# A change to a kernel

A Trainium2 kernel in raw Bass. Each change is traced through the code before it is run; then its result is given, and at the end why.

## The inputs

From the reference program:

~~~python
D_MODEL = 1024
BATCH = 1
SEQ = 256
DEPTH = 2
N_A_LAYERS = DEPTH // 2
N_B_LAYERS = DEPTH - N_A_LAYERS
D_FF = 2816
CHUNK = 128
GMLP_HALF = 2 * D_MODEL
GMLP_GROUPS = 16
GMLP_GROUP_DIM = GMLP_HALF // GMLP_GROUPS
N_HEADS = 8
QK_NOPE = 128
QK_ROPE = 64
V_DIM = 128
KV_RANK = 256
Q_RANK = 512
Q_BLOCK = 128
ROPE_THETA = 10000.0
RMS_EPS = 1e-6
LN_EPS = 1e-5
NEG_INF = -1e30
DEPTH_2 = 1
RET_HEADS = 4
RET_DK = 64
RET_DV = 128
RET_QK = RET_HEADS * RET_DK
RET_V = RET_HEADS * RET_DV
FOX_HEADS = 8
FOX_DH = 64
FOX_W = FOX_HEADS * FOX_DH
D_FF_2 = -(-8 * D_MODEL // (3 * 256)) * 256
ROPE_BASE = 10000.0
EPS = 1e-6
IN_SIZES = (RET_QK, RET_QK, RET_V, RET_V, FOX_W, FOX_W, FOX_W, FOX_HEADS, D_MODEL, D_MODEL)
IN_COLS = sum(IN_SIZES)
_drawn_inputs = setup_inputs
def setup_inputs(seed=0):
    out = dict(first_inputs(seed))
    for name, value in second_inputs(seed + 1).items():
        if name != "x":
            out[name + "_2"] = value
    return out
def setup_inputs(seed=0):
    import zlib
    import numpy as np
    out = dict(_drawn_inputs(seed))
    spreads = {}
    factors = {'ffn_post_g': 3.545,
     'mix_pre_g': 2.775,
     'gmlp_ln_g': 6.568,
     'gmlp_ln_b': 6.641,
     'gmlp_b_s': 4.179,
     'kv_norm_g': 4.416,
     'kv_a_norm_g': 4.601,
     'mla_q_norm_g': 8.0,
     'g_mix_2': 6.411,
     'g_ret_norm_2': 8.0,
     'g_fox_q_2': 8.0,
     'g_fox_k_2': 8.0,
     'g_ffn_2': 7.154}
    for name, (base, spread) in spreads.items():
        noise = np.random.default_rng([zlib.crc32(name.encode()), seed]).standard_normal(out[name].shape)
        drawn = base * np.exp(spread * noise) if base else spread * noise
        out[name] = __import__('jax').numpy.asarray(drawn.astype(out[name].dtype))
    for name, factor in factors.items():
        out[name] = (out[name] * factor).astype(out[name].dtype)
    return out
~~~

## The kernel

This version passes the check below. Parts that the changes do not touch are left out, as marked.

~~~python
from contextlib import ExitStack
import math
import numpy as np
import concourse.bass as bass
from concourse import mybir
ALU = mybir.AluOpType
ACT = mybir.ActivationFunctionType
AX_X = mybir.AxisListType.X
F32 = mybir.dt.float32
F32R = mybir.dt.float32r
I32 = mybir.dt.int32
P = 128
BANK = 512
SLOTS = 6
# ... lines 15 to 47 left out
def build(nc, a, out):
    S, D = a["x"].shape[1:]
    TT = S // P
# ... lines 51 to 69 left out
    Z_QR, Z_KR, Z_VR, Z_GT, Z_QF, Z_KF, Z_VF, Z_F, Z_AR, Z_AF = 0, 256, 512, 1024, 1536, 2048, 2560, 3072, 3080, 4104
# ... lines 71 to 73 left out
    with ctx:
# ... lines 75 to 77 left out
        def sem(name):
            if name not in sems:
                sems[name] = ctx.enter_context(nc.semaphore(name))
            return sems[name]
# ... lines 82 to 90 left out
        gpost = sb("gpost", [P, 2, D])
# ... lines 92 to 139 left out
        gfox = gpost
# ... lines 141 to 213 left out
        slot_used = [sem(f"slot_used{i}") for i in range(SLOTS)]
# ... lines 215 to 220 left out
        RET_O = [4, 5, 0, 1]
        FOX_O = [2, 3, 4, 5]
# ... lines 223 to 226 left out
        def _(sp):
            use = [0] * SLOTS
            def take(s):
                use[s] += 1
                return use[s] - 1
# ... lines 232 to 238 left out
            def gate_up(s, n, gate, up, col):
                load(s, n, (pair(s)[:, :, 0:FT], gate[:, 2 * s:2 * s + 2, bass.ds(col, FT)]),
                     (pair(s)[:, :, FT:2 * FT], up[:, 2 * s:2 * s + 2, bass.ds(col, FT)]))
            def rows(s, n, w, c):
                wc = w[:, bass.ds(c, 1), :].rearrange("p c n -> p (c n)")
                load(s, n, (raw[:, s, 0:512], wc[:, 0:512]), (raw[:, s, 512:1024], wc[:, 512:1024]))
            def chunked(w):
                return w.rearrange("(c p) n -> p c n", p=P)
            def ffn_first(w_gate, w_up):
                gate, up = chunked(w_gate), chunked(w_up)
                for s in range(4):
                    gate_up(s, take(s), gate, up, 0)
            def ffn_rest(w_gate, w_up, w_down, between=()):
                gate, up, down = chunked(w_gate), chunked(w_up), chunked(w_down)
                for f in range(2):
                    rows(4 + f, take(4 + f), down, f)
                base = [n - 1 for n in use]
                parts = len(between) + 1
                for part in range(parts):
                    with sp.Fori(1 + part * (NF - 1) // parts, 1 + (part + 1) * (NF - 1) // parts) as j:
                        for s in range(4):
                            gate_up(s, j + base[s], gate, up, j * FT)
                        for f in range(2):
                            rows(4 + f, j + base[4 + f], down, j * 2 + f)
# ... lines 263 to 279 left out
            def all_rows(slots, w):
                for c, s in enumerate(slots):
                    rows(s, take(s), w, c)
# ... lines 283 to 294 left out
            def load_post(g):
# ... lines 296 to 298 left out
                sp.dma_start(gpost[:, k % 2, :], g.partition_broadcast(P)).then_inc(sem(f"gpost_in{k % 2}"), 16)
# ... lines 300 to 305 left out
            def load_constants():
                sp.dma_start(mask[:], a["c_mask"]).then_inc(sem("mask_in"), 16)
                sp.dma_start(cos2[:], a["c_cos"].rearrange("(t p) d -> p t d", p=P)).then_inc(sem("rope2_in"), 16)
                sp.dma_start(sin2[:], a["c_sin"].rearrange("(t p) d -> p t d", p=P)).then_inc(sem("rope2_in"), 16)
                sp.dma_start(bfor[:], a["b_forget_2"][0].partition_broadcast(P)).then_inc(sem("bfor_in"), 16)
            def load_ln(dst, src, half):
                cut = slice(half * HALF // 2, (half + 1) * HALF // 2)
                sp.dma_start(dst[:, cut], src[0, cut].partition_broadcast(P)).then_inc(sem("ln_in"), 16)
            ffn_rest(a["ffn_w_gate"][0, 0], a["ffn_w_up"][0, 0], a["ffn_w_down"][0, 0],
                     (lambda: load_ln(ln_g, a["gmlp_ln_g"], 0), lambda: load_post(a["ffn_post_g"][0, 0]),
                      lambda: load_ln(ln_g, a["gmlp_ln_g"], 1), lambda: load_ws(0), lambda: load_ws(1)))
            w_in = chunked(a["gmlp_w_in"][0])
            wide(w_in, HALF, 2)
            load_ln(ln_b, a["gmlp_ln_b"], 0)
            wide(w_in, HALF + UNIT, 2)
            load_ln(ln_b, a["gmlp_ln_b"], 1)
            wide(w_in, 0, 2)
            load_post(a["mix_post_g"][0])
            wide(w_in, UNIT, 2)
            load_constants()
            all_rows(W_OUT, chunked(a["gmlp_w_out"][0]))
            ffn(a["ffn_w_gate"][0, 1], a["ffn_w_up"][0, 1], a["ffn_w_down"][0, 1],
                (lambda: load_post(a["ffn_post_g"][0, 1]), lambda: load_post(a["ffn_post_g"][1, 0])))
            dkv = chunked(a["w_dkv"])
            for c, s in enumerate(DKV):
                load(s, take(s), (pair(s)[:, 0, 0:R_KV + ROPE], dkv[:, 2 * c, :]),
                     (pair(s)[:, 1, 0:R_KV + ROPE], dkv[:, 2 * c + 1, :]))
            ukv = chunked(a["w_ukv"])
            def ukv_unit(i):
                s = UKV[i]
                w = ukv[:, i % 2, (i // 2) * UNIT:(i // 2 + 1) * UNIT]
                load(s, take(s), (raw[:, s, 0:512], w[:, 0:512]), (raw[:, s, 512:1024], w[:, 512:1024]))
            ukv_unit(0)
            ukv_unit(1)
            ffn_first(a["ffn_w_gate"][1, 0], a["ffn_w_up"][1, 0])
            ukv_unit(2)
            ukv_unit(3)
            ffn_rest(a["ffn_w_gate"][1, 0], a["ffn_w_up"][1, 0], a["ffn_w_down"][1, 0],
                     (lambda: load_post(a["mix_post_g"][1]),))
            dq = chunked(a["mla_w_dq"][0])
            for s in DQ:
                tile512(s, take(s), dq, 0)
            uq = chunked(a["mla_w_uq"][0])
            for i, s in enumerate(UQ):
                w = uq[:, i % 4, (i // 4) * 768:(i // 4 + 1) * 768]
                load(s, take(s), (raw[:, s, 0:384], w[:, 0:384]), (raw[:, s, 384:768], w[:, 384:768]))
            all_rows(WO, chunked(a["mla_w_o"][0]))
            ffn(a["ffn_w_gate"][1, 1], a["ffn_w_up"][1, 1], a["ffn_w_down"][1, 1],
                (lambda: load_post(a["ffn_post_g"][1, 1]),))
            w_in2 = chunked(a["w_in_2"][0])
            for s in range(4):
                tile512(s, take(s), w_in2, 0)
            s = 4
            load(s, take(s), (raw[:, s, 0:32].rearrange("p (c n) -> p c n", c=4), w_in2[:, 0:4, Z_F:Z_F + 8]),
                 (raw[:, s, 32:64].rearrange("p (c n) -> p c n", c=4), w_in2[:, 4:8, Z_F:Z_F + 8]))
            wide(w_in2, BANK, 5)
            sp.wait_ge(sem("h_new"), 24)
            for qk, g in ((0, a["g_fox_q_2"]), (1, a["g_fox_k_2"])):
                for head in range(H):
                    sp.dma_start(gfox[:, 0, qk * 512 + head * 64:qk * 512 + head * 64 + 64],
                                 g[0].partition_broadcast(P)).then_inc(sem("gfox_in"), 16)
            sp.dma_start(upto, a["c_upto"]).then_inc(sem("cum_c_in"), 16)
            sp.dma_start(ones, a["c_ones"]).then_inc(sem("cum_c_in"), 16)
            wide(w_in2, Z_AR, 4)
# ... lines 370 to 378 stand in the diff
                for half in range(2):
                    sp.wait_ge(sem("h_new"), 29 + 2 * t + half)
                    cut = slice(half * BANK, (half + 1) * BANK)
                    sp.dma_start(out[0, t * P:(t + 1) * P, cut], h[:, t, cut]).then_inc(sem("out_done"), 16)
            sp.wait_ge(sem("out_done"), 16 * 2 * TT)
        @block.gpsimd
        def _(pool):
            own = [0]
            def step(ins):
                own[0] += 1
                ins.then_inc(sem("pool_own"), 1)
                pool.wait_ge(sem("pool_own"), own[0])
            step(nc.gpsimd.memset(half_neg[:], -0.5))
            for name, n, scale, eps, signals, halves in roots:
                if name == "post_ffn000":
                    pool.wait_ge(sem("ws_in"), 32)
                    nc.gpsimd.affine_select(out=ws_sb, in_=ws_sb, compare_op=ALU.is_ge, fill=0.0, base=0,
                                            pattern=[[0, GROUPS], [-1, P]], channel_multiplier=1
                                            ).then_inc(sem("ws_masked"), 1)
                pool.wait_ge(*sums(name, signals))
                total = st("s_" + name)[:, 0:n]
                if halves == 2:
                    step(nc.gpsimd.tensor_tensor(total, total, st("s_" + name)[:, 1:2], ALU.add))
                step(nc.gpsimd.tensor_scalar(total, total, scale, eps, ALU.mult, ALU.add))
                nc.gpsimd.tensor_tensor(st("r_" + name), total, half_neg[:, 0:n],
                                        ALU.pow).then_inc(sem("root_ready"), 1)
                if name == "ln":
                    pool.wait_ge(sem("ln_in"), 64)
                    for t in range(TT):
                        pool.wait_ge(sem("v_normed"), t + 1)
                        step(nc.gpsimd.tensor_tensor(v_sb[:, t, :], v_sb[:, t, :], ln_g, ALU.mult))
                        nc.gpsimd.tensor_tensor(v_sb[:, t, :], v_sb[:, t, :], ln_b, ALU.add
                                                ).then_inc(sem("v_ready"), 1)
        @block.scalar
        def _(act):
            use = [0] * SLOTS
            seen = {}
            own = [0]
            def count(name, by=1):
                seen[name] = seen.get(name, 0) + by
                return seen[name]
            def high(s, n, gain=None, width=None, each=None):
                act.wait_ge(raw_in[s], n * 32 + 32)
                if not (isinstance(n, int) and n == 0):
                    act.wait_ge(slot_used[s], n)
                if gain is not None:
                    for c in range(2):
                        cut, k = slice(c * BANK, c * BANK + (width or BANK)), gain_col[gain] + 2 * s + c
                        ins = nc.scalar.activation(whi[:, s, cut], raw[:, s, cut], ACT.Copy, scale=gcol[:, k:k + 1])
                elif each is not None:
                    ins = nc.scalar.activation(whi[:, s, 0:width], raw[:, s, 0:width], ACT.Copy, scale=gcol[:, each:each + 1])
                else:
                    ins = nc.scalar.copy(whi[:, s, 0:width or UNIT], raw[:, s, 0:width or UNIT])
                ins.then_inc(hi_done[s], 1)
            def take(s):
                use[s] += 1
                return use[s] - 1
            def highs(slots, gain=None, width=None):
                for s in slots:
                    high(s, take(s), gain, width)
            def following(gain=None, width=None):
                return lambda s: high(s, take(s), gain, width)
            def gated_tile(t, pre):
                nc.scalar.activation(hid[:, t, :], ps[:, 4 + t, 0:FT], ACT.Silu, scale=st(f"r_{pre}{t}")
# ... lines 443 to 445 left out
            def ffn_first(name, pre):
# ... lines 447 to 453 left out
                act.wait_ge(slot_used[3], use[3])
                gated_tile(1, pre)
                more(3)
            def ffn_rest(name, pre, then=None):
# ... lines 458 to 466 left out
                with act.Fori(1, NF - 1) as j:
                    for s in range(3):
                        high(s, j + base[s], name)
                    act.wait_ge(slot_used[3], j + base[3])
# ... lines 471 to 480 left out
                highs([4])
                turned_tile(0)
                highs([5])
                last = slot_used[3], use[3]
# ... lines 485 to 493 left out
            def latest(s):
                return slot_used[s], use[s]
# ... lines 496 to 547 left out
            def wide(pairs, gain, root, func, dst, then, opening, between=None, before_last=None):
                base = list(use)
                def tile(i, par, more, first=False):
# ... lines 551 to 561 left out
                    act.wait_ge(slot_used[3], i * 2 + (base[3] + par))
# ... lines 563 to 589 left out
            highs([0, 1, 2, 3], "ffn00")
# ... lines 591 to 594 left out
            highs([4, 5])
# ... lines 596 to 609 left out
            highs([4, 5])
            for r in range(GROUPS // 2):
# ... lines 612 to 614 left out
                if r >= 2 and r < 7:
                    highs(W_OUT[2 * r + 2:2 * r + 4])
            done = latest(W_OUT[-1])
            after_rows("post_mix0", "pre_ffn01", done, following("ffn01"))
            highs([4, 5])
# ... lines 620 to 623 left out
            def ukv_high(i):
                high(UKV[i], take(UKV[i]), width=UNIT, each=gain_col["kva"] + i % 2)
# ... lines 626 to 651 left out
            for half in range(2):
# ... lines 653 to 656 left out
                if half == 0:
                    highs([4, 5])
# ... lines 659 to 662 left out
            def uq_high(i):
                high(UQ[i], take(UQ[i]), width=768, each=gain_col["q"] + i % 4)
# ... lines 665 to 686 left out
            def queries_out(half):
                act.wait_ge(slot_used[UQ[4 * half + 3]], q_uses[half])
# ... lines 689 to 694 left out
                act.wait_ge(sem("qrt_full"), r + 1)
                nc.scalar.copy(qrt[:, 2 * r:2 * r + 2, :].rearrange("p c n -> p (c n)"), ps[:, 0, :]
                               ).then_inc(sem("qrt_ready"), 1)
            queries_turned(0)
            uq_high(6)
            uq_high(7)
            def exponentials(kind, scale, probs, turned_probs, sums_of, after=None):
                for i in range(H + 1):
                    if i < H:
                        act.wait_ge(sem(kind + "_max_ready"), i + 1)
                        for t in range(TT):
                            blk = probs[:, i % 3, 0:P] if t == 0 else probs[:, i % 3, P:3 * P]
                            ins = nc.scalar.activation(blk, blk, ACT.Exp, bias=st(f"{kind}_nmax{i}", TT)[:, t:t + 1],
                                                       scale=scale, accum_out=sums_of(i, t))
                        ins.then_inc(sem(kind + "_exp_done"), 1)
                    if i >= 1:
                        act.wait_ge(sem(kind + "_pt_full"), i)
                        nc.scalar.copy(turned_probs[:, (i - 1) % 2, :], ps[:, 6, 0:3 * P]
                                       ).then_inc(sem(kind + "_pt_ready"), 1)
                        if after:
                            after(i - 1)
            def outputs_high(i):
                act.wait_ge(sem("flip_full"), count("flip_full"))
                nc.scalar.copy(kthi[:, i:i + 2, :].rearrange("p c n -> p (c n)"), ps[:, 7, :]
                               ).then_inc(sem("flip_high"), 1)
            def between_heads(i):
                if i == 1:
                    queries_out(1)
                    queries_turned(1)
                if i in (2, 3, 4):
                    highs(WO[2 * i - 4:2 * i - 2])
                if i in (2, 4, 6):
                    outputs_high(i - 2)
                if i == H - 1:
                    highs(WO[6:8])
            exponentials("mla", MLA_SCALE, p_sb, pt_sb, lambda i, t: st(f"mla_sum{i % 2}", TT)[:, t:t + 1], between_heads)
            outputs_high(H - 2)
            done = latest(WO[-1])
            after_rows("post_mix1", "pre_ffn11", done, following("ffn11"))
            highs([4, 5])
            ffn_first("ffn11", "pre_ffn11")
            ffn_rest("ffn11", "pre_ffn11", following("mix2"))
            after_ffn("post_ffn11", "pre_mix2", latest(5))
            act.wait_ge(sem("f_gained"), 1)
            highs([4], width=64)
            f_done = latest(4)
            wide(3, "mix2", "pre_mix2", ACT.Copy, lambda t, c: z[:, t, bass.ds(c, BANK)], following("mix2"), True)
            act.wait_ge(*f_done)
            for t in range(TT):
                ins = nc.scalar.activation(z[:, t, Z_F:Z_F + 8], ps[:, t, 0:8], ACT.Copy, scale=st(f"r_pre_mix2{t}"))
            ins.then_inc(sem("f_ready"), 1)
            act.wait_ge(sem("logf_x"), 1)
            nc.scalar.activation(logf[:, 1, :], logf[:, 1, :], ACT.Exp, scale=-1.0).then_inc(sem("logf_e"), 1)
            act.wait_ge(sem("logf_e"), 1)
            nc.scalar.activation(logf[:, 1, :], logf[:, 1, :], ACT.Ln, bias=1.0).then_inc(sem("logf_l"), 1)
            def retention_turned():
                for r in range(2):
                    act.wait_ge(sem("rqk_full"), r + 1)
                    nc.scalar.copy(turned[:, 2 * r:2 * r + 2, :].rearrange("p c n -> p (c n)"), ps[:, 2 + r, :]
                                   ).then_inc(sem("rqk_ready"), 1)
                act.wait_ge(sem("wide_read"), 2 + 8 + 6)
                for t in range(TT):
                    ins = nc.scalar.activation(z[:, t, Z_GT:Z_GT + 512], z[:, t, Z_GT:Z_GT + 512], ACT.Silu)
# ... lines 758 to 770 stand in the diff
            exponentials("fox", 1.0, p2_sb, pt2_sb, lambda i, t: st("fox_sums", TT * H)[:, t * H + i:t * H + i + 1],
                         between_heads)
            flip_high(0, 6)
            flip_high(1, 7)
            highs(OUT2[0:4])
            count("tile0_done")
            flip_high(0, 4)
            flip_high(0, 5, 4)
            flip_high(1, 6)
            flip_high(1, 7, 4)
            highs(OUT2[4:6])
            highs(OUT2[6:8])
            after_rows(None, "pre_ffn2", None, following("ffn2"))
            highs([4, 5])
            ffn_first("ffn2", "pre_ffn2")
            ffn_rest("ffn2", "pre_ffn2")
        @block.vector
        def _(dve):
            use = [0] * SLOTS
            seen = {}
            own = [0]
            def count(name, by=1):
                seen[name] = seen.get(name, 0) + by
                return seen[name]
            def mark(ins):
                own[0] += 1
                ins.then_inc(sem("dve_own"), 1)
            def settle():
                dve.wait_ge(sem("dve_own"), own[0])
            def f32(x):
                return x.bitcast(F32)
            def low(s, n, gain=None, width=None, each=None):
                dve.wait_ge(hi_done[s], n + 1)
                if gain is not None:
                    for c in range(2):
                        cut, k = slice(c * BANK, c * BANK + (width or BANK)), gain_col[gain] + 2 * s + c
                        ins = nc.vector.scalar_tensor_tensor(out=wlo[:, s, cut], in0=raw[:, s, cut], scalar=gcol[:, k:k + 1],
                                                             in1=f32(whi[:, s, cut]), op0=ALU.mult, op1=ALU.subtract)
                elif each is not None:
                    ins = nc.vector.scalar_tensor_tensor(out=wlo[:, s, 0:width], in0=raw[:, s, 0:width],
                                                         scalar=gcol[:, each:each + 1], in1=f32(whi[:, s, 0:width]),
                                                         op0=ALU.mult, op1=ALU.subtract)
                else:
                    w = slice(0, width or UNIT)
                    ins = nc.vector.tensor_tensor(wlo[:, s, w], raw[:, s, w], f32(whi[:, s, w]), ALU.subtract)
                ins.then_inc(lo_done[s], 1)
            def take(s):
                use[s] += 1
                return use[s] - 1
            def lows(slots, gain=None, width=None):
                for s in slots:
                    low(s, take(s), gain, width)
            def following(gain=None, width=None):
                return lambda s: low(s, take(s), gain, width)
            def gated_tile(t, pre, n):
                dve.wait_ge(sem("silu_done"), n)
                nc.vector.scalar_tensor_tensor(out=hid[:, t, :], in0=ps[:, 4 + t, FT:2 * FT], scalar=st(f"r_{pre}{t}"),
                                               in1=hid[:, t, :], op0=ALU.mult, op1=ALU.mult
                                               ).then_inc(sem("hid_ready"), 1)
            def ffn_first(name, pre):
                more = following(name)
                count("tile0_done")
                gated_tile(0, pre, count("silu_done"))
                for s in range(3):
# ... lines 835 to 837 left out
            def ffn_rest(name, pre, then=None):
# ... lines 839 to 864 left out
                lows([4])
                turned_tile(0)
                lows([5])
# ... lines 868 to 877 left out
            def latest(s):
                return slot_used[s], use[s]
            def acc_gained(k, t, half):
# ... lines 881 to 883 left out
                ins = nc.vector.tensor_tensor(fg[:, t, cut], ps[:, 2 * t + half, :], gpost[:, k % 2, cut], ALU.mult)
                if half:
                    ins.then_inc(sem("acc_read"), 1)
                else:
                    mark(ins)
            def renew(name, t):
# ... lines 890 to 892 left out
                for half in range(2):
                    cut = slice(half * BANK, (half + 1) * BANK)
                    nc.vector.scalar_tensor_tensor(out=h[:, t, cut], in0=fg[:, t, cut], scalar=st(f"r_{name}{t}"),
                                                   in1=h[:, t, cut], op0=ALU.mult, op1=ALU.add).then_inc(sem("h_new"), 1)
# ... lines 897 to 952 left out
            def wide(pairs, gain, then):
# ... lines 954 to 960 left out
                for s in range(4):
                    low(s, take(s), gain)
# ... lines 963 to 966 left out
            def rotate(dst, x, cos, sin, heads, tmp):
# ... lines 968 to 972 left out
                mark(nc.vector.tensor_tensor(t0, x1, c, ALU.mult))
                mark(nc.vector.tensor_tensor(t1, x2, s, ALU.mult))
                settle()
                mark(nc.vector.tensor_tensor(dst[:, :, 0:RH], t0, t1, ALU.subtract))
                settle()
                mark(nc.vector.tensor_tensor(t0, x2, c, ALU.mult))
                mark(nc.vector.tensor_tensor(t1, x1, s, ALU.mult))
                settle()
                mark(nc.vector.tensor_tensor(dst[:, :, RH:2 * RH], t0, t1, ALU.add))
# ... lines 982 to 986 left out
            mark(nc.vector.tensor_copy(posf, pos_i[:]))
            settle()
            for t in range(TT):
                mark(nc.vector.tensor_scalar(ang[:, t, :], freq, posf[:, t:t + 1], None, ALU.mult))
            settle()
            for quarter, dst in ((0.25, turns), (0.0, red)):
                mark(nc.vector.tensor_scalar(whole, ang, 1.0 / (2.0 * math.pi), quarter, ALU.mult, ALU.add))
                settle()
                mark(nc.vector.tensor_scalar(whole, whole, ROUND, -ROUND, ALU.add, ALU.add))
                settle()
                src = ang
                for part in TWO_PI:
                    for t in range(TT):
                        mark(nc.vector.scalar_tensor_tensor(out=dst[:, t, :], in0=whole[:, t, :], scalar=-part,
                                                            in1=src[:, t, :], op0=ALU.mult, op1=ALU.add))
                    settle()
                    src = dst
                mark(nc.vector.tensor_scalar(dst, dst, quarter * 2.0 * math.pi, PI_DOWN, ALU.add, ALU.min))
# ... lines 1005 to 1008 left out
            lows([0, 1, 2, 3], "ffn00")
            flip_low(1, 6)
            flip_low(1, 7, 4)
            lows([4, 5])
# ... lines 1013 to 1020 left out
            for k in range(2 * V_TILES):
                if k + 1 < 2 * V_TILES:
                    lows([0, 1, 2, 3], "mix0")
                else:
                    lows([0, 1, 2, 3])
                if k < V_TILES:
                    dve.wait_ge(sem("wide_read"), 2 + k + 1)
                    for t in range(TT):
                        mark(nc.vector.bn_stats(st("bn", 48)[:, (4 * t + k) * 6:(4 * t + k) * 6 + 6],
                                                v_sb[:, t, k * BANK:(k + 1) * BANK]))
                if k == V_TILES - 1:
                    settle()
                    for t in range(TT):
                        mark(nc.vector.bn_aggr(st("mv", 16)[:, 2 * t:2 * t + 2], st("bn", 48)[:, 24 * t:24 * t + 24]))
# ... lines 1035 to 1037 left out
                if V_TILES <= k < V_TILES + TT:
                    t = k - V_TILES
                    nc.vector.tensor_scalar(v_sb[:, t, :], v_sb[:, t, :], mv[:, t, 0:1], st("r_ln")[:, t:t + 1],
                                            ALU.subtract, ALU.mult).then_inc(sem("v_normed"), 1)
            def mix(r):
                dve.wait_ge(sem("spatial_full"), r + 1)
                for g in (2 * r, 2 * r + 1):
                    k = gain_col["bs"] + g
                    ug = u_sb[:, :, g * GD:(g + 1) * GD]
                    ins = nc.vector.scalar_tensor_tensor(
                        out=ug, in0=ps[:, 4 + r % 2, (g % 2) * S:(g % 2) * S + S].rearrange("p (n d) -> p n d", n=TT),
                        scalar=gcol[:, k:k + 1], in1=ug, op0=ALU.add, op1=ALU.mult)
# ... lines 1050 to 1052 left out
            for r in range(GROUPS // 2):
# ... lines 1054 to 1056 left out
                if r == 0:
                    lows([4, 5])
                if r >= 2 and r < 7:
                    lows(W_OUT[2 * r + 2:2 * r + 4])
            done = latest(W_OUT[-1])
            after_rows("post_mix0", 1, done, following("ffn01"))
            lows([4, 5])
# ... lines 1064 to 1067 left out
            def ukv_low(i):
                low(UKV[i], take(UKV[i]), width=UNIT, each=gain_col["kva"] + i % 2)
# ... lines 1070 to 1073 left out
            for t in range(TT):
                ins = nc.vector.tensor_tensor_reduce(out=fg[:, t, 0:R_KV], in0=ckv[:, t, 0:R_KV], in1=ckv[:, t, 0:R_KV],
                                                     scale=1.0, scalar=0.0, op0=ALU.mult, op1=ALU.add,
# ... lines 1077 to 1085 left out
            for t in range(TT):
                ins = nc.vector.tensor_scalar(ckv[:, t, 0:R_KV], ckv[:, t, 0:R_KV], st("r_kva")[:, t:t + 1], None, ALU.mult)
# ... lines 1088 to 1099 left out
            for half in range(2):
                dve.wait_ge(*v_done[half])
                nc.vector.tensor_copy(v_mla[:, :, half * 512:(half + 1) * 512], ps[:, 6:8, :]).then_inc(sem("v_read"), 1)
                if half == 0:
                    lows([4, 5])
# ... lines 1105 to 1108 left out
            def uq_low(i):
                low(UQ[i], take(UQ[i]), width=768, each=gain_col["q"] + i % 4)
# ... lines 1111 to 1130 left out
            def softmax(kind, scale, probs, add_mask, after, normalise=True):
                def masked(i):
# ... lines 1133 to 1138 left out
                    mark(nc.vector.tensor_reduce(mx[:, 0:1], probs[:, i % 3, 0:P], AX_X, ALU.max))
                    mark(nc.vector.tensor_reduce(mx[:, 1:2], probs[:, i % 3, P:3 * P], AX_X, ALU.max))
                    settle()
                    nc.vector.tensor_scalar(st(f"{kind}_nmax{i}", TT), mx, -scale, None, ALU.mult
                                            ).then_inc(sem(kind + "_max_ready"), 1)
                def normed(i):
                    dve.wait_ge(sem(kind + "_exp_done"), i + 1)
                    rcp = st(f"{kind}_rcp{i % 2}", TT)
                    mark(nc.vector.reciprocal(rcp, st(f"{kind}_sum{i % 2}", TT)))
                    settle()
                    nc.vector.tensor_scalar(probs[:, i % 3, 0:P], probs[:, i % 3, 0:P], rcp[:, 0:1], None, ALU.mult)
                    nc.vector.tensor_scalar(probs[:, i % 3, P:3 * P], probs[:, i % 3, P:3 * P], rcp[:, 1:2], None,
                                            ALU.mult).then_inc(sem(kind + "_p_ready"), 1)
# ... lines 1152 to 1160 left out
            def between_heads(i):
# ... lines 1162 to 1165 left out
                if i in (2, 3, 4):
                    lows(WO[2 * i - 4:2 * i - 2])
                if i == H - 1:
                    lows(WO[6:8])
# ... lines 1170 to 1172 left out
            def mla_mask(i, dst):
                nc.vector.scalar_tensor_tensor(out=dst[:, 0:P], in0=ps[:, 4 + i % 2, 0:P], scalar=st("r_q0"),
                                               in1=mask[:, 0:P], op0=ALU.mult, op1=ALU.add)
                return nc.vector.scalar_tensor_tensor(out=dst[:, P:3 * P], in0=ps[:, 4 + i % 2, P:3 * P],
                                                      scalar=st("r_q1"), in1=mask[:, P:3 * P],
                                                      op0=ALU.mult, op1=ALU.add)
# ... lines 1179 to 1182 left out
            lows([4, 5])
            ffn_first("ffn11", "pre_ffn11")
            ffn_rest("ffn11", "pre_ffn11", following("mix2"))
            after_ffn("post_ffn11", 5, latest(5))
            s = 4
            dve.wait_ge(raw_in[s], 32 * use[s] + 32)
            f_raw = raw[:, s, 0:8 * KC].rearrange("p (c n) -> p c n", c=KC)
            k = gain_col["mix2"]
            nc.vector.tensor_tensor(f_raw, f_raw, gcol[:, k:k + KC].unsqueeze(2).to_broadcast([P, KC, 8]), ALU.mult
                                    ).then_inc(sem("f_gained"), 1)
            lows([4], width=64)
            count("tile0_done")
            wide(3, "mix2", following("mix2"))
            dve.wait_ge(sem("f_ready"), 1)
            dve.wait_ge(sem("bfor_in"), 16)
            for t in range(TT):
                mark(nc.vector.tensor_tensor(logf[:, 0, 8 * t:8 * t + 8], z[:, t, Z_F:Z_F + 8], bfor[:], ALU.add))
            settle()
            nc.vector.scalar_tensor_tensor(out=logf[:, 1, :], in0=logf[:, 0, :], scalar=-1.0, in1=logf[:, 0, :],
                                           op0=ALU.mult, op1=ALU.max).then_inc(sem("logf_x"), 1)
            mark(nc.vector.tensor_scalar(logf[:, 2, :], logf[:, 0, :], 0.0, None, ALU.min))
            settle()
            for k in range(3):
                lows([0, 1, 2, 3], "mix2")
                if k == 0:
                    dve.wait_ge(sem("wide_read"), 2 + 8 + 6)
                    dve.wait_ge(sem("rope2_in"), 32)
                    for t in range(TT):
                        rotate(ro_t[:, t, :].rearrange("p (h r) -> p h r", h=8),
                               z[:, t, 0:512].rearrange("p (h r) -> p h r", h=8), cos2[:, t, :], sin2[:, t, :], 8, st_sb)
                if k == 1:
                    squares = turned.rearrange("p a b -> p (a b)").rearrange("p (t n) -> p t n", t=TT)
                    mark(nc.vector.tensor_tensor(squares, z[:, :, Z_QF:Z_QF + 1024], z[:, :, Z_QF:Z_QF + 1024], ALU.mult))
                    settle()
                    for qk, name in enumerate(("foxq", "foxk")):
                        nc.vector.tensor_reduce(st("s_" + name).rearrange("p (t h) -> p t h", t=TT),
                                                squares[:, :, qk * 512:qk * 512 + 512].rearrange("p t (h r) -> p t h r", h=H),
                                                AX_X, ALU.add).then_inc(sem("sum_ready"), 1)
                    dve.wait_ge(sem("logf_l"), 1)
                    nc.vector.tensor_tensor(logf[:, 0, :], logf[:, 2, :], logf[:, 1, :], ALU.subtract
                                            ).then_inc(sem("logf_ready"), 1)
                    settle()
                    dve.wait_ge(*sums("foxk", 1))
                    nc.vector.memset(st("rotated2"), 0.0).then_inc(sem("r_rotated"), 1)
                if k == 2:
                    for qk, name in enumerate(("foxq", "foxk")):
                        dve.wait_ge(*rooted(name))
                        for t in range(TT):
                            zh = z[:, t, Z_QF + qk * 512:Z_QF + qk * 512 + 512].rearrange("p (h r) -> p h r", h=H)
                            mark(nc.vector.tensor_tensor(zh, zh, st("r_" + name)[:, 8 * t:8 * t + 8].unsqueeze(2)
                                                         .to_broadcast([P, H, 64]), ALU.mult))
            settle()
            dve.wait_ge(sem("cum_full"), 1)
            nc.vector.tensor_copy(cum.rearrange("p t h -> p (t h)"), ps[:, 2, 0:16]).then_inc(sem("cum_ready"), 1)
            dve.wait_ge(sem("cumt_full"), 1)
            nc.vector.tensor_scalar(ncumt, ps[0:8, 3, 0:S], -1.0, None, ALU.mult).then_inc(sem("ncumt_ready"), 1)
            dve.wait_ge(sem("gfox_in"), 16 * 2 * H)
            for t in range(TT):
                zz = z[:, t, Z_QF:Z_QF + 1024]
                ins = nc.vector.tensor_tensor(zz, zz, gfox[:, 0, :], ALU.mult)
            ins.then_inc(sem("fqk_normed"), 1)
            dve.wait_ge(sem("decay_in"), 16)
            for i in range(HR):
                dve.wait_ge(sem("rst_full"), i + 1)
                if i >= 2:
# ... lines 1248 to 1261 stand in the diff
                mark(nc.vector.bn_stats(st("bn", 48)[:, 6 * k:6 * k + 6], ps[:, t, i * P:(i + 1) * P]))
            settle()
            for k in range(TT * HR):
                mark(nc.vector.bn_aggr(st("mv", 16)[:, 2 * k:2 * k + 2], st("bn", 48)[:, 6 * k:6 * k + 6]))
            settle()
            nc.vector.tensor_copy(st("s_ret"), mv[:, :, 1]).then_inc(sem("sum_ready"), 1)
            for k in range(TT * HR):
                t, i = divmod(k, HR)
                mark(nc.vector.scalar_tensor_tensor(out=ro_t[:, t, i * P:(i + 1) * P], in0=ps[:, t, i * P:(i + 1) * P],
                                                    scalar=mv[:, k, 0:1], in1=z[:, t, Z_GT + i * P:Z_GT + (i + 1) * P],
                                                    op0=ALU.subtract, op1=ALU.mult))
            dve.wait_ge(*rooted("ret"))
            settle()
            for t in range(TT):
                rt = ro_t[:, t, :].rearrange("p (h n) -> p h n", h=HR)
                nc.vector.tensor_tensor(rt, rt, st("r_ret")[:, HR * t:HR * (t + 1)].unsqueeze(2).to_broadcast([P, HR, P]),
# ... lines 1278 to 1283 stand in the diff
                                               in1=mask[:, 0:P], op0=ALU.add, op1=ALU.add)
                return nc.vector.scalar_tensor_tensor(out=dst[:, P:3 * P], in0=ps[:, 4 + i % 2, P:3 * P],
                                                      scalar=cum[:, 1, i:i + 1], in1=mask[:, P:3 * P],
                                                      op0=ALU.add, op1=ALU.add)
            dve.wait_ge(sem("cum_ready"), 1)
            def fox_out(half):
                dve.wait_ge(sem("fpv_full"), half + 1)
                for t in range(TT):
                    k = t * H + half * 4
                    rcp = st("fox_rcp", TT * H)[:, k:k + 4]
                    mark(nc.vector.reciprocal(rcp, st("fox_sums", TT * H)[:, k:k + 4]))
                    settle()
                    nc.vector.tensor_tensor(
                        z[:, t, Z_QF + half * S:Z_QF + (half + 1) * S].rearrange("p (h d) -> p h d", h=4),
                        ps[:, 7, t * S:(t + 1) * S].rearrange("p (h d) -> p h d", h=4),
                        rcp.unsqueeze(2).to_broadcast([P, 4, 64]), ALU.mult).then_inc(sem("fo_ready"), 1)
            def between_heads(i):
                if i == 5:
                    fox_out(0)
                    lows(FOX_O[2:4])
                    yf_done[0] = latest(FOX_O[3])
                if i == 6:
                    dve.wait_ge(*yr_done)
                    for t in range(TT):
                        ins = nc.vector.tensor_tensor(fg[:, t, :], acc(t), z[:, t, Z_AR:Z_AR + D], ALU.mult)
                    ins.then_inc(sem("yr_read"), 1)
            softmax("fox", 1.0, p2_sb, fox_mask, between_heads, normalise=False)
            fox_out(1)
            flip_low(0, 6)
            flip_low(1, 7)
            lows(OUT2[0:2])
            for t in range(TT):
                zf = z[:, t, Z_AF:Z_AF + D]
                if t == 0:
                    tile0()
                    dve.wait_ge(sem("yr_read"), 1)
                else:
                    dve.wait_ge(*yf_done[0])
                mark(nc.vector.tensor_tensor(zf, acc(t), zf, ALU.mult))
                settle()
                nc.vector.tensor_tensor(fg[:, t, :], fg[:, t, :], zf, ALU.add).then_inc(sem("merged"), 1)
                if t == 0:
                    lows(OUT2[2:4])
                    flip_low(0, 4)
                    flip_low(0, 5, 4)
            flip_low(1, 6)
            flip_low(1, 7, 4)
            lows(OUT2[4:6])
            lows(OUT2[6:8])
            done = latest(OUT2[7])
            after_rows(None, None, done, following("ffn2"))
            lows([4, 5])
            ffn_first("ffn2", "pre_ffn2")
            ffn_rest("ffn2", "pre_ffn2")
            for t, done in enumerate(((sem("tile0_done"), count("tile0_done")), latest(5))):
                dve.wait_ge(*done)
                for half in range(2):
                    cut = slice(half * BANK, (half + 1) * BANK)
                    nc.vector.tensor_tensor(h[:, t, cut], ps[:, 2 * t + half, :], h[:, t, cut], ALU.add
                                            ).then_inc(sem("h_new"), 1)
        @block.tensor
        def _(pe):
            use = [0] * SLOTS
            seen = {}
# ... lines 1348 to 1363 left out
            def take(s):
                use[s] += 1
                return use[s] - 1
# ... lines 1367 to 1383 left out
            def tile_product(n_of, bank=4):
                for s in range(4):
# ... lines 1386 to 1391 left out
                    ins.then_inc(slot_used[s], 1)
            def opening(k, n_of, width=BANK):
                base = seen["kt_ready"] - 2
                for t in range(TT):
                    for s in range(4):
# ... lines 1397 to 1405 left out
                        if t:
                            ins.then_inc(slot_used[s], 1)
# ... lines 1408 to 1414 left out
            def row_unit(slots, c, last):
                s = slots[c]
                made(s, take(s))
                for t in range(TT):
                    ins = row_chunk(s, c, t, c == 0, last)
                ins.then_inc(slot_used[s], 1)
            def end_rows(slots, chunks, k):
                tail = range(chunks - 4, chunks)
                for t in range(TT):
                    for c in tail:
                        if t == 0:
                            made(slots[c], take(slots[c]))
# ... lines 1427 to 1429 left out
                        if t:
                            ins.then_inc(slot_used[slots[c]], 1)
# ... lines 1432 to 1437 left out
            def ffn_first(k):
                opening(k, lambda s: use[s])
                for s in range(4):
                    take(s)
            def ffn_rest():
# ... lines 1443 to 1454 left out
                def down(j, first=False):
                    pe.wait_ge(sem("ht_low"), j + (b_ht + 1))
                    for f in range(2):
# ... lines 1458 to 1460 left out
                        ins.then_inc(slot_used[4 + f], 1)
                def gate_up(j, t):
                    for s in range(4):
# ... lines 1464 to 1468 left out
                        if t:
                            ins.then_inc(slot_used[s], 1)
# ... lines 1471 to 1495 left out
                for f in range(2):
                    down_chunk(f, 1, True).then_inc(slot_used[4 + f], 1)
# ... lines 1498 to 1544 left out
            def gmlp_out(r):
                pe.wait_ge(sem("kt_ready"), kt_base + r + 1)
                for c in (2 * r, 2 * r + 1):
                    s = W_OUT[c]
                    made(s, take(s))
                    for t in range(TT):
                        ins = row_chunk(s, c, t, c == 0, False)
                    ins.then_inc(slot_used[s], 1)
# ... lines 1553 to 1575 left out
            for s in range(4):
                take(s)
            pe.wait_ge(sem("ckv_ready"), TT)
            tile_product(lambda s: use[s])
            for s in range(4):
                take(s)
# ... lines 1582 to 1593 left out
            for half in range(2):
                units = UKV[2 * half:2 * half + 2]
                for s in units:
                    made(s, take(s))
# ... lines 1598 to 1608 left out
                for t in range(TT):
                    for c, s in enumerate(units):
                        ins = product(ps[:, 6 + t, :], kt(8 + c, t),
                                      slot(s, lambda x: x.rearrange("p (h n) -> p h n", h=4)[:, :, P:2 * P]), c == 0, c == 1)
                        if t == TT - 1:
                            ins.then_inc(slot_used[s], 1)
# ... lines 1615 to 1619 left out
            for s in range(4):
                take(s)
# ... lines 1622 to 1625 left out
            def q_rope(half):
                units = UQ[4 * half:4 * half + 4]
                for s in units:
                    made(s, take(s))
# ... lines 1630 to 1635 left out
            def q_nope(half, b):
                units = UQ[4 * half:4 * half + 4]
                for e in range(2):
                    at_ = (2 * b + e) * QW
                    for c, s in enumerate(units):
                        ins = product(ps[:, NOPE_BANK[half][b], e * S:(e + 1) * S], slot(s, lambda x: x[:, at_:at_ + P]), kt(c),
                                      c == 0, c == 3)
                        if b and e:
                            ins.then_inc(slot_used[s], 1)
# ... lines 1645 to 1713 left out
            made(4, take(4))
# ... lines 1715 to 1717 left out
            ins.then_inc(slot_used[4], 1)
# ... lines 1719 to 1722 left out
            def gate_step(s):
# ... lines 1724 to 1728 left out
                ins.then_inc(slot_used[s], 1)
# ... lines 1730 to 1800 left out
            def ret_out(i):
# ... lines 1802 to 1806 left out
                if 2 <= i < 6:
                    row_unit(RET_O, i - 2, i == 5)
# ... lines 1809 to 1819 left out
            for t in range(TT):
                pe.wait_ge(sem("kt_ready"), fox_kt - 1 + t)
                for c in range(4):
                    if t == 0:
                        made(FOX_O[c], take(FOX_O[c]))
                    elif c == 3:
                        flip_merged(0)
                    ins = row_chunk(FOX_O[c], c, t, c == 0, c == 3)
                    if t:
                        ins.then_inc(slot_used[FOX_O[c]], 1)
                if t == 0:
                    ins.then_inc(sem("tile0_done"), 1)
            for t in range(TT):
                pe.wait_ge(sem("kt_ready"), fox_kt + 2 * t + 1)
                for c in range(4):
                    if t == 0:
                        made(OUT2[c], take(OUT2[c]))
# ... lines 1837 to 1839 left out
                    if t:
                        ins.then_inc(slot_used[OUT2[c]], 1)
# ... lines 1842 to 1860 left out
~~~

## The check

Each version is built for the chip and then run in the instruction-level simulator with its race detector on. The run must end, and the outputs must be finite and agree with the reference within bounds. A version can fail by a data race, a semaphore race, a deadlock, NaN or inf, wrong values, a read of memory that it has not written, or a refusal by the build. The simulator fills memory that was never written with NaN and refuses most reads of bytes that still belong to an earlier tile.

## Change 1, to the kernel above

~~~diff
--- before.py
+++ after.py
@@ -370,9 +370,12 @@
             sp.dma_start(decay, a["c_decay"].rearrange("p (h n) -> p h n", h=HR)).then_inc(sem("decay_in"), 16)
             sp.dma_start(gfox[:, 1, 0:512], a["g_ret_norm_2"][0].partition_broadcast(P)).then_inc(sem("gret_in"), 16)
             all_rows(RET_O, chunked(a["w_ret_o_2"][0]))
-            all_rows(FOX_O, chunked(a["w_fox_o_2"][0]))
+            for c in range(2):
+                rows(FOX_O[c], take(FOX_O[c]), chunked(a["w_fox_o_2"][0]), c)
             sp.wait_ge(sem("rst_ready"), HR)
             sp.dma_start(sel[0:8], a["c_sel"].rearrange("k (h q) -> k h q", h=8)).then_inc(sem("sel_in"), 16)
+            for c in range(2, 4):
+                rows(FOX_O[c], take(FOX_O[c]), chunked(a["w_fox_o_2"][0]), c)
             all_rows(OUT2, chunked(a["w_out_2"][0]))
             ffn(a["w_gate_2"][0], a["w_up_2"][0], a["w_down_2"][0])
             for t in range(TT):
@@ -758,13 +761,13 @@
                 ins.then_inc(sem("gate_ready"), 1)
             wide(2, "mix2", "pre_mix2", ACT.Sigmoid, lambda t, c: z[:, t, bass.ds(c + Z_AR, BANK)], following(), False,
                  before_last=retention_turned)
-            highs(RET_O[0:2])
             for r in range(4):
                 act.wait_ge(sem("fqk_full"), r + 1)
                 nc.scalar.copy(turned[:, 2 * r:2 * r + 2, :].rearrange("p c n -> p (c n)"), ps[:, 4 + r, :]
                                ).then_inc(sem("fqk_ready"), 1)
             flip_high(0, 6)
             flip_high(1, 7)
+            highs(RET_O[0:2])
             def between_heads(i):
                 if i == 4:
                     highs(FOX_O[2:4])
@@ -1248,14 +1251,13 @@
                     dve.wait_ge(sem("rpv_done"), i - 1)
                 nc.vector.tensor_tensor(st_sb[:, i % 2, :], ps[:, 4 + i % 2, 0:3 * P], decay[:, i, :], ALU.mult
                                         ).then_inc(sem("rst_ready"), 1)
+                if i == 2:
+                    dve.wait_ge(sem("gret_in"), 16)
+                    dve.wait_ge(sem("gate_ready"), 1)
+                    for t in range(TT):
+                        gate = z[:, t, Z_GT:Z_GT + 512]
+                        mark(nc.vector.tensor_tensor(gate, gate, gpost[:, 1, 0:512], ALU.mult))
                 lows([i])
-            lows(RET_O[0:2])
-            yr_done = slot_used[RET_O[3]], use[RET_O[3]]
-            dve.wait_ge(sem("gret_in"), 16)
-            dve.wait_ge(sem("gate_ready"), 1)
-            for t in range(TT):
-                gate = z[:, t, Z_GT:Z_GT + 512]
-                mark(nc.vector.tensor_tensor(gate, gate, gpost[:, 1, 0:512], ALU.mult))
             dve.wait_ge(sem("rpv_done"), HR)
             for k in range(TT * HR):
                 t, i = divmod(k, HR)
@@ -1278,6 +1280,8 @@
                                         ALU.mult).then_inc(sem("ro_ready"), 1)
             flip_low(0, 6)
             flip_low(1, 7)
+            lows(RET_O[0:2])
+            yr_done = slot_used[RET_O[3]], use[RET_O[3]]
             yf_done = [None]
             def fox_mask(i, dst):
                 nc.vector.scalar_tensor_tensor(out=dst[:, 0:P], in0=ps[:, 4 + i % 2, 0:P], scalar=cum[:, 0, i:i + 1],
~~~

### Trace

1. The hunks in order.
 - SP: `all_rows(FOX_O, ...)` is split. Slots 2 and 3 load before `sp.wait_ge(sem("rst_ready"), HR)` and the `sel` DMA; slots 4 and 5 load after them.
 - ACT: `highs(RET_O[0:2])` (slots 4, 5; `raw`, `whi`, `hi_done`) moves below the `fqk_full` loop and the two `flip_high` calls.
 - DVE: the gate multiply, with its waits on `gret_in` and `gate_ready`, moves into trip i = 2 of the retention loop. `lows(RET_O[0:2])` and `yr_done` leave the place after the loop.
 - DVE: `lows(RET_O[0:2])` and `yr_done` reappear after `flip_low(1, 7)`.

2. SP order and slot counts. `RET_O = [4, 5, 0, 1]` and `FOX_O = [2, 3, 4, 5]`. The old take order was 4, 5, 0, 1, 2, 3, 4, 5, followed by OUT2. The new one is the same, because the `sel` DMA takes no slot. Each `take(s)` therefore returns the same n, and `rows(FOX_O[c], ..., c)` keeps row block c with its slot: c = 0, 1 in slots 2, 3 and c = 2, 3 in slots 4, 5. The `raw_in[s]` thresholds `n * 32 + 32` on ACT are unchanged.

3. Can SP stop at `rst_ready` 4 while something needed for it is still unloaded? DVE increments `rst_ready` in trips 0 to 3, and trips 0 to 2 each end with `lows([i])` before the next trip. These lows cover slots 0, 1, 2 as RET_O[2], RET_O[3], FOX_O[0]; trip 3 covers slot 3, FOX_O[1]. All four loads are issued before the SP wait. Their highs come from `following()` in ACT's `wide(2, ...)`, which precedes every moved ACT line. The fourth increment even comes before `lows([3])`. SP cannot hold up its own wait here.

4. Would the old SP order have mattered? The new load of FOX_O[2] reuses slot 4 after RET_O[0]. The body of `load` is left out, but whichever consumer it waits on, that consumer now depends on the later `lows(RET_O[0:2])`. Issuing `sel` first means `sel` does not depend on it. After `sel` the printed SP lines are only the later weight loads and the output stores. DVE reaches `lows(RET_O[0:2])` through `rpv_done`, `rooted("ret")` and the flips, none of which names FOX_O[2:4].

5. Does the earlier `sel` DMA overwrite bytes still in use? Its wait for `rst_ready` 4 is kept. The fourth increment is attached to the last multiply that reads `decay[:, 3, :]`. The Trainium skill's PSUM page says an increment attached to an engine instruction fires on its completion, so those decay reads are over. The declaration of `sel` is left out. In the old program the slot-4 load stood in front of `sel`; DVE's `lows(RET_O[0:2])` then preceded `rpv_done` HR, so that chain gave no protection to the later retention reads either. The printed lines show no reader newly exposed.

6. Gate multiply at i = 2. DVE first waits `rst_full` 3 and `rpv_done` 1, writes `st_sb[:, 0, :]` and signals `rst_ready` 3. It then waits `gret_in` 16 and `gate_ready` 1. Is `gret_in` certain? Its DMA is issued on SP before `all_rows(RET_O, ...)`, well before the `rst_ready` wait, into `gfox[:, 1, 0:512]`, and `gfox = gpost`, which is what the multiply reads as `gpost[:, 1, 0:512]`. The wait stands in front of the read.

7. Could `gate_ready` need something DVE gives only after trip 2? ACT's `retention_turned` waits `rqk_full` 1 and 2 and `wide_read` 16, runs two Silu instructions over `z[:, t, Z_GT:Z_GT + 512]`, and signals. DVE already passed `wide_read` 16 at k = 0. `rqk_full` comes from PE, which receives `rst_ready` 1 to 3 before DVE stops. The function runs as `before_last`, ahead of the last wide tile, whose four lows were issued in the k = 0 to 2 loop. No demand leads back to trip 2's remainder.

8. Are the gate values written before use and exclusively held? Only the t = 1 Silu carries the increment, and the Trainium skill's PSUM page calls the ScalarE queue strict FIFO, as the wait at the old place also relied on; DVE's wait is the same wait. Both new multiplies are in-place `tensor_tensor` over 512 SBUF columns with equal shapes, legal for VectorE. They are marked, raising `own[0]` by 2. The consumer is the `scalar_tensor_tensor` with `in1=z[:, t, Z_GT + ...]`; two `settle()` calls after `bn_stats` and `bn_aggr` wait on the full `dve_own` count, the gate marks included.

9. Neighbours: the next instruction, `low(2)`, touches `raw`, `whi` and `wlo` of slot 2 only. Trip 3 multiplies `ps[:, 5, ...]` into `st_sb[:, 1, :]` after `rpv_done` 2. Neither overlaps the gate.

10. ACT and DVE cross order. ACT now runs fqk copies r = 0 to 3, flips in banks 6 and 7, then highs 4, 5. DVE runs `ro_ready`, `flip_low(0, 6)`, `flip_low(1, 7)`, then lows 4, 5. Does a flip wait for RET_O[0:2]? The flips transpose the `ro_t` data, and `ro_ready` follows the normalisation, which names no slot 4 or 5. DVE's `dve.wait_ge(hi_done[s], n + 1)` meets ACT highs already due at that point. Both engines place the pair after the flips, so neither waits on the other in a circle.

11. Does PE want RET_O[0:2] earlier? `row_unit(RET_O, i - 2, i == 5)` is called in `ret_out` for i = 2 to 5; the calls themselves are left out. The old flips also had to precede these products, since they supply the left operand. DVE `softmax("fox", ...)` and ACT `exponentials("fox", ...)` both come after the moved pair. The high still waits `slot_used`, covering reuse of `whi` and `wlo`.

12. `yr_done`: `RET_O[3]` is slot 1, and `use[1]` last changes in `lows([1])`. Moving the tuple past slots 4 and 5 leaves its number the same. It is bound before `between_heads(6)` reads it. At i = 4 ACT's `highs(FOX_O[2:4])` waits the RET_O[0:2] uses in slots 4 and 5, before which heads 2 and 3 supply them; the counts do not change.

13. Weighing: no increment is added or lost, slot counts agree across SP, ACT and DVE, and no printed cycle remains. The riskiest new access is the in-place gate multiply during trip 2; `dve.wait_ge(sem("gate_ready"), 1)` with the `gret_in` wait closes its inputs and the later `settle()` closes its output. Remaining doubt lies with the hidden PE order and the placement of `sel`. The forecast is a pass.

Verdict before the run: it passes the check (chance of passing: 87 in 100).

### Result

The version passed the check.

## Why change 1 passed

A near version deadlocked:

~~~text
DeadlockException: Deadlock detected!
simulate(): machine quiescent with 24 timeline(s) still parked — deadlock:
  core 0 I-1466: parked on SemWait { wait: SyncWait { sync_type: semaphore, id: 143, ant_name: Some("rst_ready"), wait_mode: sem_ge_imm, wait_value: Some(4), wait_reg: None }, receive_overhead_ns: 0 }
  core 0 I-1767: parked on SemWait { wait: SyncWait { sync_type: semaphore, id: 147, ant_name: Some("sum_ready"), wait_mode: sem_ge_imm, wait_value: Some(45), wait_reg: None }, receive_overhead_ns: 35 }
[cut]
~~~

From that version to this one:

~~~diff
--- before.py
+++ after.py
@@ -371,7 +371,10 @@
             sp.dma_start(gfox[:, 1, 0:512], a["g_ret_norm_2"][0].partition_broadcast(P)).then_inc(sem("gret_in"), 16)
             all_rows(RET_O, chunked(a["w_ret_o_2"][0]))
+            for c in range(2):
+                rows(FOX_O[c], take(FOX_O[c]), chunked(a["w_fox_o_2"][0]), c)
             sp.wait_ge(sem("rst_ready"), HR)
             sp.dma_start(sel[0:8], a["c_sel"].rearrange("k (h q) -> k h q", h=8)).then_inc(sem("sel_in"), 16)
-            all_rows(FOX_O, chunked(a["w_fox_o_2"][0]))
+            for c in range(2, 4):
+                rows(FOX_O[c], take(FOX_O[c]), chunked(a["w_fox_o_2"][0]), c)
             all_rows(OUT2, chunked(a["w_out_2"][0]))
             ffn(a["w_gate_2"][0], a["w_up_2"][0], a["w_down_2"][0])
~~~

The fragile place is `sp.wait_ge(sem("rst_ready"), HR)`. DVE gives one `rst_ready` per retention trip, and `lows([i])` closes each trip. By the slot order these lows consume RET_O[2], RET_O[3], FOX_O[0] and FOX_O[1] in slots 0 to 3. So the fourth increment comes only after `lows([2])`, whose `dve.wait_ge(hi_done[s], n + 1)` needs ACT's high of FOX_O[0], and that needs `raw_in` of slot 2.

The new `for c in range(2):` rows issue FOX_O[0:2] before the SP wait, so slot 2 arrives and trip 3 can run. FOX_O[2:4] stays behind the wait; no low that the fourth increment needs uses it.

The near version put all of `all_rows(FOX_O, ...)` after the wait. SP then waited for 4 while DVE stood in `lows([2])` with `rst_ready` at 3. The message shows a wait for `rst_ready` at 4, likely SP's, and a wait for `sum_ready` at 45, likely Pool waiting for a later DVE sum. It does not print the DVE wait itself.

In the kernel before the change the complete `all_rows(FOX_O, ...)` stood before the wait. The rule comes from the code: a queue must not wait on a count whose producer needs something issued later on that queue. The moved gate multiply is covered by its `gret_in` and `gate_ready` waits and the later `settle()`.

The trace in hindsight. The forecast was right. Step 3 decided it: it asked whether SP could stop at `rst_ready` 4 with a needed load unissued, mapped slots 0, 1, 2 to RET_O[2], RET_O[3], FOX_O[0], and found those loads ahead of the wait. The near run confirms that dependency. 

Steps 4, 5, 7, 10, 11 and 12 leaned on left-out bodies: `load`, the `sel` declaration, `wide`, the flips, and the PE calls of `ret_out`. The pass settles, for the simulator, the doubts step 13 left about PE order and the placement of `sel`; nothing about a chip follows.

To carry over. When loads are moved across a semaphore wait on the queue that issues them, list what the producer of that count consumes before its last increment, mapping slot indices to actual tiles, and check that each such load is issued before the wait.
